# A change to a kernel

A Trainium2 kernel in raw Bass. Each change is traced through the code before it is run; then its result is given, and at the end why.

## The inputs

From the reference program:

~~~python
D_MODEL = 1024
BATCH = 1
SEQ = 128
DEPTH = 2
DEC_BATCH = 1
DEC_SEQ = 512
PAST_LEN = 128
GRID_W = 64
H_A = 4
DK_A = 128
DV_A = 128
CONV_K = 3
CHUNK = 64
H_B = 4
DQK_B = 64
DV_B = 2 * DQK_B
H_C = 8
NOPE_C = 128
ROPE_C = 64
V_C = 128
Q_LORA = 384
KV_LORA = 256
D_FF = 2816
N_EXPERTS = 8
TOP_K = 2
D_FF_EXPERT = 1408
ROPE_BASE = 10000.0
Q_BLOCK = 128
EPS = 1e-6
EVEN_IN_SIZES = (H_A * DK_A, H_A * DK_A, H_A * DV_A, H_A * DV_A, H_A, H_A, H_A, H_A,
                 H_B * 2 * DQK_B, H_B * 2 * DQK_B, H_B * DV_B)
EVEN_IN = sum(EVEN_IN_SIZES)
ODD_IN = Q_LORA + KV_LORA + ROPE_C
kernel_name = 'hybrid_deltanet_diffattn_mla_dit_step'
f32 = jnp.float32
~~~

The reference program's inputs, by name, type and shape:

~~~text
x_prompt: float32 [1, 128, 1024]
x_sample: float32 [1, 512, 1024]
state_delta: float32 [1, 1, 2, 4, 128, 128]
cache_diff_k: float32 [1, 1, 4, 128, 128]
cache_diff_v: float32 [1, 1, 4, 128, 128]
cache_mla_ckv: float32 [1, 1, 128, 256]
cache_mla_krope: float32 [1, 1, 128, 64]
c: float32 [1, 1024]
c_ctx: float32 [1024]
mod_w: float32 [2, 1024, 6144]
mod_b: float32 [2, 6144]
norm_mix: float32 [2, 1024]
norm_ffn: float32 [2, 1024]
final_norm: float32 [1024]
ev_w_in: float32 [1, 1024, 3600]
ev_conv_w: float32 [1, 3, 1536]
ev_a_log: float32 [1, 2, 4]
ev_dt_bias: float32 [1, 2, 4]
ev_onorm: float32 [1, 128]
ev_lambda: float32 [1, 4, 64]
ev_subln: float32 [1, 128]
ev_w_out: float32 [1, 1024, 1024]
ffn_w_gu: float32 [1, 1024, 5632]
ffn_w_down: float32 [1, 2816, 1024]
od_w_in: float32 [1, 1024, 704]
od_q_norm: float32 [1, 384]
od_kv_norm: float32 [1, 256]
od_w_uq: float32 [1, 384, 1536]
od_w_ukv: float32 [1, 256, 2048]
od_w_out: float32 [1, 1024, 1024]
moe_router: float32 [1, 1024, 8]
moe_w_gu: float32 [1, 8, 1024, 2816]
moe_w_down: float32 [1, 8, 1408, 1024]
~~~

## The kernel

This version passes the check below. Parts that the changes do not touch are left out, as marked.

~~~python
from contextlib import ExitStack
import numpy as np
import concourse.bass as bass
from concourse import mybir
ALU = mybir.AluOpType
ACT = mybir.ActivationFunctionType
AX = mybir.AxisListType
F32 = mybir.dt.float32
U32 = mybir.dt.uint32
I32 = mybir.dt.int32
F32R = mybir.dt.float32r
P = 128
D = 1024
KD = D // P
# ... lines 15 to 18 left out
NT = T // P
HT = T // 2
# ... lines 21 to 26 left out
NE = 8
EC = 1408 // P
# ... lines 29 to 38 left out
IT = 2 * P
ITEMS = (2 * T + NE * (IT - 1)) // IT
# ... lines 41 to 44 left out
C_ID, C_ONE, C_TRI, C_NEG, C_LVL, C_ROT = 0, 128, 256, 512, 768, 768 + LEVELS * 256
C_IOTA = C_ROT + 128
C_EPS = C_IOTA + IT
# ... lines 48 to 51 left out
S_NORM, S_MODB, S_CONV = 0, 40, 136
# ... lines 53 to 56 left out
        self.slots, self.used, self.stages = slots, [0] * slots, {}
    def plan(self, stage, each, turns=1):
# ... lines 59 to 61 left out
    def use(self, stage, j, turn=0):
        before, per, _, _ = self.stages[stage]
        s = j % self.slots
        return s, turn * per[s] + before[s] + j // self.slots
class Steps:
    def __init__(self, eng, sem):
        self.eng, self.sem, self.n, self.off = eng, sem, 0, 0
# ... lines 69 to 73 left out
    def then(self, ins):
        self.did(ins)
        self.sync()
# ... lines 77 to 81 left out
def spread(ap, axis, n):
    v = ap.unsqueeze(axis)
    shape = list(v.shape)
    shape[axis] = n
    return v.broadcast_to(shape)
# ... lines 87 to 99 left out
def program(nc, I, O):
    with ExitStack() as ctx:
        def sb(name, shape, dt=F32):
            return ctx.enter_context(nc.sbuf_tensor(name, shape, dt))
        def sem(name):
            return ctx.enter_context(nc.semaphore(name))
        with ExitStack() as plain:
            cst = plain.enter_context(nc.sbuf_tensor("cst", [P, CST], F32))
            wring = plain.enter_context(nc.sbuf_tensor("wring", [P, WS, WB], F32))
            hT = plain.enter_context(nc.sbuf_tensor("hT", [P, KD, T], F32))
            tmp = plain.enter_context(nc.sbuf_tensor("tmp", [P, KD * T], F32))
            arena = plain.enter_context(nc.sbuf_tensor("arena", [P, 25600], F32))
# ... lines 112 to 126 left out
        modcol = sb("modcol", [P, 12 * 16])
        modA = sb("modA", [P, 4, KD, 2])
        rstd = sb("rstd", [P, T])
        gates_sb = sb("gates_sb", [P, 5 * 16])
        dsm = sb("dsm", [P, 7, 2, NT, H])
        att = sb("att", [P, 16])
        slot_i = att[:, 0:2 * NT].bitcast(I32).rearrange("p (a t) -> p a t", a=2)
        osd = sb("osd", [P, NT * H])
        item_expert = sb("item_expert", [1, I_WHERE + 2 * TURNS], I32)
        slot_of = sb("slot_of", [P, 2, NT])
        z_dram, x_dram = (nc.dram_tensor(n, (2, NB, B32 * B32), F32, kind="Internal").ap() for n in ("tri_blocks", "inv_blocks"))
        swap_dram = nc.dram_tensor("swap", (4, 2, ROPE, T), F32, kind="Internal").ap()
        rows_dram = nc.dram_tensor("rows", ((ITEMS + 1) * IT, D), F32, kind="Internal").ap()
        tokw = dsm[:, 0, :, :, 0]
        ps = ctx.enter_context(nc.psum_tensor("ps", [P, 4, 1024], F32))
        def pair(slot, n=HT):
            return ps[:, slot, :].rearrange("p (b n) -> p b n", b=2)[:, :, 0:n]
        ident, ones = cst[:, C_ID:C_ID + P], cst[:, C_ONE:C_ONE + P]
# ... lines 145 to 147 left out
        eps = cst[:, C_EPS:C_EPS + 1]
        cos, sin = cossin[:, 0, :], cossin[:, 1, :]
        def chunks(base, n, width):
            return arena[:, base:base + n * width].rearrange("p (n w) -> p n w", n=n)
# ... lines 152 to 155 left out
        xc = xT[:, :].rearrange("p (k t) -> p k t", k=KD)
# ... lines 157 to 161 left out
        zeros = arena[:, 24064:25088]
# ... lines 163 to 184 left out
        hhi, hlo = exact(0, NT, D), exact(5120, NT, D)
        whi = [exact(10240, 3, WB)[:, s, :] for s in range(3)] + [exact(0, 3, WB)[:, s, :] for s in range(3)]
        ahi, alo = exact(16384, EC, IT), exact(19200, EC, IT)
        sel = exact(22016, NT, IT)
# ... lines 189 to 195 stand in the diff
                    + [exact(FC * T, 2, T)[:, k, :] for k in range(2)])
        dhi = exact((FC + 2) * T, 4, LK * P)
# ... lines 198 to 224 left out
        ps_full = [sem(f"ps_full{s}") for s in range(4)]
        ps_free = [sem(f"ps_free{s}") for s in range(4)]
# ... lines 227 to 251 left out
            sem(n) for n in ("eo_hi_ready", "eo_lo_ready", "eo_whi_ready", "eo_wlo_ready"))
# ... lines 253 to 261 stand in the diff
            sem(n) for n in ("dhi_ready", "dlo_ready", "lead_ready", "left_ready", "left_pool_ready"))
# ... lines 263 to 272 left out
        kv_out, state_out, mla_out, y_out = (sem(n) for n in ("kv_out", "state_out", "mla_out", "y_out"))
        astep = Steps(nc.scalar, act_step)
        R = Ring(4)
# ... lines 276 to 295 left out
        NORM_AT = {t: 4 * i for i, t in enumerate(t for tiles in NORMED for t in tiles)}
# ... lines 297 to 302 stand in the diff
                ("cum", 1, 1), ("tri", len(TRI), 1), ("scan", len(STEP), 1), ("eo", len(EO), 1),
# ... lines 304 to 314 stand in the diff
                return *R_end.use(stage, j, turn), end_full, end_free
            return *R.use(stage, j, turn), ps_full, ps_free
        def filled(last, stage, j, turn=0):
            s, _, written, _ = slot_use(stage, j, turn)
            last.then_inc(written[s], 1)
        def freed(last, stage, j, turn=0):
            s, _, _, free = slot_use(stage, j, turn)
            last.then_inc(free[s], 1)
        def take(stage, j, turn=0):
            s, n, _, free = slot_use(stage, j, turn)
            if not (isinstance(n, int) and n == 0):
                nc.tensor.wait_ge(free[s], n)
            return s
        def full(eng, stage, j, turn=0):
            s, n, written, _ = slot_use(stage, j, turn)
            eng.wait_ge(written[s], n + 1)
            return s
        def done(eng, stage, j, turn=0):
            s, n, _, free = slot_use(stage, j, turn)
            eng.wait_ge(free[s], n + 1)
        loads = {
# ... lines 336 to 347 left out
            "oi": (I["w_oi"], WB, 3, 1, lambda j: ("oi", 2 * j + 1)),
            "uqn": (I["w_uq"][0:2], 1536, 2, 1, lambda j: ("uqn", 4 * j + 3)),
            "uqr": (I["w_uq"][2:3], 1536, 1, 1, lambda j: ("uqr", uq_order.index(("P", 3)))),
# ... lines 351 to 357 stand in the diff
                 for turn in range(turns) for j in range(each)]
        place = {what: i for i, what in enumerate(order)}
        def wuse(stage, j, turn=0):
# ... lines 361 to 367 left out
        def block(stage, j, turn=0):
            s, n = wuse(stage, j, turn)
            nc.tensor.wait_ge(w_full[s], 16 * (n + 1))
            return wring[:, s, :]
        def load(sync, stage, j, turn=0, expert=0):
            dram, size, each, _, _ = loads[stage]
# ... lines 374 to 392 left out
        def kn_lo(c):
            if c < 6:
                s, _ = wuse("oo", c // 2 % 2, c // 4)
                return wring_x[:, s, c % 2 * TK:(c % 2 + 1) * TK]
            base = (23808, 19968)[c - 6]
            return arena_x[:, base:base + TK]
        def load_stage(sync, stage):
# ... lines 400 to 407 stand in the diff
                    if stage == "mod2":
# ... lines 409 to 437 left out
        def load_moe(sync, j, turn, expert):
# ... lines 439 to 446 left out
            else:
                sync.wait_ge(w_used, (turn - 1) * 2 + (j - 1))
            if j < EC:
                src, size = I["w_mgu"][bass.ds(expert * EC + j, 1), :, :], WB
            else:
                half, part = (j - EC) // 3, (j - EC) % 3
# ... lines 453 to 455 left out
        def load_items(sync):
# ... lines 457 to 461 left out
            with sync.Fori(0, ITEMS) as turn:
                with sync.If(turn < n):
# ... lines 464 to 466 left out
                    sync.wait_ge(rows_dma, 16 * 2 * NT)
                    full(sync, "moe", at("xt3"), turn - 1)
                    sync.dma_start(xt, rows_dram[bass.ds((turn + 1) * IT, IT), :].rearrange("(m p) c -> p m c", p=P)
                                   ).then_inc(x_rows_in, 16)
                    for j in range(EC, EC + 6):
                        load_moe(sync, j, turn, e)
# ... lines 473 to 487 stand in the diff
            return nc.tensor.matmul(out, lhsT, rhs, start=first, stop=last)
        def pe_linear(stage, j, turn, weights, source, n=HT, h_base=None):
# ... lines 490 to 497 left out
            last.then_inc(ps_full[s], 1)
            return s
        def pe_first(stage, chunks_, h_base):
            weights, slots = [cols(block(stage, c // 2), KD, 256, c % 2) for c in range(chunks_)], []
            for k in range(KD):
                nc.tensor.wait_ge(h_ready, h_base + k + 1)
                for c in range(chunks_):
# ... lines 505 to 509 left out
                    if k == KD - 1:
                        last.then_inc(ps_full[slots[c]], 1)
# ... lines 512 to 632 left out
        def act_colnorm(act, stage, groups, base, scale, squared=False):
# ... lines 634 to 856 left out
                        done(nc.tensor, stage, at[("turn", i, 0)])
# ... lines 858 to 935 left out
        def act_oohi(act, n, part):
            s, use = wuse("oo", n % 2, n // 2)
# ... lines 938 to 940 left out
        def dve_oolo(dve, n, part):
            dve.wait_ge(oohi_ready, 2 * n + part + 1)
            s, _ = wuse("oo", n % 2, n // 2)
# ... lines 944 to 962 left out
        def pe_oo():
            for n in range(4):
                s_w, _ = wuse("oo", n % 2, n // 2)
# ... lines 966 to 986 left out
        def step(*what):
            return STEP.index(what)
        def heads_of(d):
# ... lines 990 to 995 stand in the diff
            full(pool, "obn", H - 1)
# ... lines 997 to 1007 left out
            nc.gpsimd.tensor_tensor(diag, diag, ident, ALU.add).then_inc(diag_ready, 1)
            for t in range(NT):
                pool.wait_ge(e_out, t + 1)
                for d in range(2):
                    nc.gpsimd.tensor_tensor(quad(DTs[:, t, :])[:, d, :, :], quad(dE[t % 2])[:, d, :, :],
                                            spread(beta[:, d, t, :], 2, P), ALU.mult).then_inc(eb_ready, 1)
# ... lines 1014 to 1021 left out
            pool.wait_ge(x_init, 1)
            substitute(nc.gpsimd, st, 1)
# ... lines 1024 to 1030 stand in the diff
                        if t:
                            full(pool, "tri", prod("T1", t - 1, lv, d))
                        mask = cst[:, C_LVL + (lv * 2 + d) * P:C_LVL + (lv * 2 + d + 1) * P]
                        nc.gpsimd.tensor_tensor(quad(dC[n])[:, d, :, :], quad(DTs[:, t, :])[:, d, :, :],
                                                spread(mask, 1, H), ALU.mult).then_inc(cm_ready[n], 1)
            pool.wait_ge(xt_ready, 2 * NT)
            pool.dma_start(Sst[1], I["state"]).then_inc(state_in, 16)
        def substitute(eng, st, d):
            order = "p (r c) -> p r c" if d else "p (c r) -> p r c"
            L, X = (ap.rearrange(order, r=B32) for ap in (zin[d], xin[d]))
            for k in range(B32 - 1):
                rest, n = B32 - 1 - k, k + 1
                part = ztmp[d][:, 0:rest * n].rearrange("p (r c) -> p r c", r=rest)
# ... lines 1044 to 1050 left out
        def pe_delta():
# ... lines 1052 to 1056 left out
            mm(ps[:, s, 40:80], ones, g_.rearrange("p d t h -> p (d t h)"), True, True).then_inc(ps_full[s], 1)
# ... lines 1058 to 1136 left out
        def act_mod_b(act, stage, j, b):
            s, n = full(act, stage, j), MOD_FIRST + b
            for i in range(2):
                last = nc.scalar.activation(modcol[:, n * 4 + 2 * i:n * 4 + 2 * i + 2], ps[:, s, 2 * i:2 * i + 2], ACT.Identity,
                                            bias=wsm[:, S_MODB + n * 2 + i:S_MODB + n * 2 + i + 1])
# ... lines 1142 to 1198 left out
        def act_turned(act, t):
            s = full(act, "tri", prod("turn", t))
            nc.scalar.activation(dD, ps[:, s, :], ACT.Copy).then_inc(ps_free[s], 1)
        def dve_delta(dve, st):
            s = full(dve, "cum", 0)
            nc.vector.tensor_copy(dsm[:, 2:4, :, :, :].rearrange("p i d t h -> p (i d t h)"), ps[:, s, 0:80]
                                  ).then_inc(ps_free[s], 1)
            done(dve, "cum", 0)
# ... lines 1207 to 1213 stand in the diff
                    last = nc.vector.tensor_tensor(E[:, d, :, :], quad(ps[:, s, :])[:, d, :, :],
                                                   spread(gcum[:, d, t, :], 2, P), ALU.subtract)
# ... lines 1216 to 1707 left out
        UP = [("uqn", 0), ("uqn", 1), ("uqr", 0), ("kn", 0), ("vv", 0)]
# ... lines 1709 to 1813 left out
        def act_odd_qkv(act):
# ... lines 1815 to 1821 left out
            for c in range(4):
# ... lines 1823 to 1825 left out
                nc.scalar.activation(qraw[:, c % 2, :].rearrange("p (b n) -> p b n", b=2), pair(s), ACT.Copy,
                                     scale=scale).then_inc(ps_free[s], 1)
# ... lines 1828 to 1831 left out
        def dve_odd(dve, st):
# ... lines 1833 to 1839 left out
            for c in range(HC):
                dve.wait_ge(qkhi_ready, c + 1)
                s, _ = R.use("uqn", c)
# ... lines 1843 to 1864 left out
            for c in range(HC):
                dve.wait_ge(qkhi_ready, HC + c + 1)
                if c == 7:
                    dve.wait_ge(rope_lo_ready, 5)
                    dve.wait_ge(mla_out, 32)
                s, _ = R.use("kn", c)
# ... lines 1871 to 1880 left out
        rt = gates_sb[:, 0:NT * NE].rearrange("p (t e) -> p t e", e=NE)
# ... lines 1882 to 1884 left out
        cnt, tiles_e, bigs, smalls, to_big, to_small, big1, small1, in_big, in_first, at_small, d_second, d_first, at_second = (
            tmp[:, MISC + 528 + 8 * i:MISC + 536 + 8 * i] for i in range(14))
        place3, who3 = (tmp[:, MISC + 640 + 24 * i:MISC + 664 + 24 * i] for i in range(2))
        match = tmp[:, MISC + 690:MISC + 690 + (ITEMS + 1) * 3 * NE].rearrange("p (i e) -> p i e", e=3 * NE)
        base = rows8(0)
# ... lines 1890 to 1913 stand in the diff
                mm(ps[:, s, d * NE:NT * NE], ones, ohs[:, 0:(NT - d) * NE], False, d == NT - 1)
# ... lines 1915 to 1929 stand in the diff
            for t in range(NT):
                st.then(nc.vector.max_index(topi[:, t, :], top[:, t, :], rt[:, t, :]))
            nc.vector.tensor_copy(topf, topi)
            nc.vector.tensor_tensor(tw, top[:, :, 1], top[:, :, 0], ALU.subtract).then_inc(top_ready, 1)
# ... lines 1934 to 1939 left out
            dve.wait_ge(top_exp, 1)
# ... lines 1941 to 1955 stand in the diff
            st.then(nc.vector.tensor_scalar(bigs, cnt, float(P), None, ALU.is_gt))
            st.then(nc.vector.scalar_tensor_tensor(bigs, cnt, float(P + IT), bigs, ALU.is_gt, ALU.add))
            nc.vector.tensor_tensor(smalls, tiles_e, bigs, ALU.subtract)
# ... lines 1959 to 1982 left out
            nc.vector.tensor_copy(item_expert[0:1, 0:ITEMS + 1], whof[0:1, :]).then_inc(items_ready, 1)
# ... lines 1984 to 1995 left out
            st.then(nc.vector.tensor_tensor(prd, prd, spread(d_first, 1, NT), ALU.mult))
            st.then(nc.vector.tensor_tensor(base, base, pos, ALU.add))
            st.then(nc.vector.tensor_tensor(pos, base, prd, ALU.add))
# ... lines 1999 to 2006 stand in the diff
            st.then(last)
            for t in range(NT):
                last = nc.vector.scalar_tensor_tensor(sel[:, t, :], iota, slot_of[:, 1, t:t + 1],
# ... lines 2010 to 2013 left out
        def act_whi(act, b, i):
            s, n = wuse("moe", b, i)
            act.wait_ge(w_full[s], 16 * (n + 1))
            if b >= WS + 1:
                full(act, "moe", ITEM.index(f"gu{b - WS - 1}"), i)
            elif b in (0, 1, 5):
                full(act, "moe", ITEM.index("dn0"), i - 1)
            elif b in (3, 4):
                full(act, "moe", ITEM.index("dn1"), i - 1)
            elif not isinstance(i, int):
                act.wait_ge(w_used, (i - 1) * 2 + 1)
            nc.scalar.activation(whi[b % 6][:, 0:wsize(b)], wslot[s][:, 0:wsize(b)], ACT.Copy).then_inc(whi_ready, 1)
# ... lines 2026 to 2033 left out
        def pe_wlo(b, i):
# ... lines 2035 to 2038 left out
            return wslot_x[wuse("moe", b, i)[0]]
        def xpart(part, k):
# ... lines 2041 to 2054 stand in the diff
                                 ).then_inc(ps_free[s], 1)
        def pe_item(i, tiles):
            at = ITEM.index
            def turned(j):
                done(nc.tensor, "moe", at(f"gu{j}"), i)
# ... lines 2060 to 2062 left out
                last.then_inc(ps_full[s], 1)
            done(nc.tensor, "moe", at("xt3"), i - 1)
            for j in range(EC):
# ... lines 2066 to 2076 left out
                last.then_inc(ps_full[s], 1)
# ... lines 2078 to 2080 left out
            for half in range(2):
# ... lines 2082 to 2084 left out
                for b in range(3):
                    blk, ks = EC + 3 * half + b, range(4 * b, min(4 * b + 4, EC))
                    if half == 0:
                        done(nc.tensor, "moe", at(f"tr{ks[-1]}"), i)
# ... lines 2089 to 2101 left out
                    if half == 1 and b < 2:
                        last.then_inc(w_used, 1)
                last.then_inc(ps_full[s], 1)
        def pe_place(at):
            return nc.tensor.value_load(item_expert[0:1, bass.ds(at + I_WHERE, 1)], min_val=0, max_val=ITEMS - 1)
        def pe_turn_x(i):
            nc.tensor.wait_ge(x_rows_in, i * 16 + 16)
            for q in range(4):
                s = take("moe", ITEM.index(f"xt{q}"), i)
                for k in range(2):
                    for m in range(2):
                        last = nc.tensor.transpose(ps[:, s, k * IT + m * P:k * IT + (m + 1) * P],
# ... lines 2114 to 2125 stand in the diff
                with nc.tensor.If(turn < n_small):
# ... lines 2127 to 2143 stand in the diff
                with act.If(i < n):
                    for j in range(EC):
# ... lines 2146 to 2150 left out
                        nc.scalar.activation(sgE[:, j % 2, :, :], pair(s, P), ACT.Silu).then_inc(silu_ready, 1)
# ... lines 2152 to 2155 left out
                    act_whi(act, EC + 3, i)
                    act_ahi(act, EC - 1, i)
# ... lines 2158 to 2168 stand in the diff
        def dve_xlo(dve, q, i):
            dve.wait_ge(xhi_ready, i * 4 + (q + 1))
            s, _ = R.use("moe", ITEM.index(f"xt{q}"), i)
            nc.vector.tensor_tensor(xg[:, q, 1, :], ps[:, s, 0:2 * IT], xg[:, q, 0, :].bitcast(F32), ALU.subtract
                                    ).then_inc(ps_free[s], 1)
        def act_ahi(act, j, i):
            s = full(act, "moe", ITEM.index(f"tr{j}"), i)
            nc.scalar.activation(ahi[:, j, :], ps[:, s, 0:IT], ACT.Copy).then_inc(ahi_ready, 1)
        def dve_alo(dve, j, i):
            dve.wait_ge(ahi_ready, i * EC + (j + 1))
            s, _ = R.use("moe", ITEM.index(f"tr{j}"), i)
# ... lines 2180 to 2192 stand in the diff
                        out=rows_dram, out_offset=bass.IndirectOffsetOnAxis(ap=slot_i[:, a, t:t + 1], axis=0),
                        in_=hrow[t], in_offset=None).then_inc(rows_dma, 16)
        def pool_moe(pool):
            n = items_of(pool)
            with pool.Fori(0, ITEMS) as i:
# ... lines 2198 to 2215 stand in the diff
            n = items_of(dve)
            with dve.Fori(0, ITEMS) as i:
                with dve.If(i < n):
                    for j in range(EC):
# ... lines 2220 to 2226 left out
                        s, _ = R.use("moe", at(f"gu{j}"), i)
# ... lines 2228 to 2240 left out
                    dve_xlo(dve, 2, i)
                    dve_xlo(dve, 3, i)
# ... lines 2243 to 2309 stand in the diff
            for t in range(NT):
                sync.wait_ge(out_ready, t + 1)
                sync.dma_start(y[:, :, tile(t)], hT[:, :, tile(t)]).then_inc(y_out, 16)
# ... lines 2313 to 2315 left out
        def _(sync):
            sync.dma_start(wsm[:, :], I["wsm"]).then_inc(consts_in, 16)
            sync.dma_start(cst[:, 0:C_COLS], I["cst"]).then_inc(consts_in, 16)
            sync.dma_start(lam_in[:, :], I["lam"]).then_inc(consts_in, 16)
            sync.dma_start(cossin[:, :, :], I["cossin"]).then_inc(consts_in, 16)
            sync.dma_start(xT[:, :], I["x"]).then_inc(x_in, 16)
# ... lines 2322 to 2328 left out
        def _(pool):
# ... lines 2330 to 2332 left out
            nc.gpsimd.memset(zeros, 0.0).then_inc(rows_zero, 1)
            pool.dma_start(kT[:, :, T:TK], I["ck"]).then_inc(caches_in, 16)
            pool.dma_start(vB[:, NT, :], I["cv"]).then_inc(caches_in, 16)
# ... lines 2336 to 2362 left out
        def _(act):
            act.wait_ge(consts_in, 16 * 4)
            nc.scalar.activation(csilu[:, :], wsm[:, S_C:S_C + 16], ACT.Silu).then_inc(csilu_ready, 1)
            for i in range(2):
                s = full(act, "lam", i)
                nc.scalar.activation(lam_e[:, i:i + 1], ps[:, s, 0:1], ACT.Exp).then_inc(ps_free[s], 1)
# ... lines 2369 to 2389 left out
            act_odd_qkv(act)
# ... lines 2391 to 2396 stand in the diff
            act.preload_act_table_set(LOG_EXP)
            act_fin(act)
        @block_.vector
        def _(dve):
# ... lines 2401 to 2443 left out
        def _(pe):
# ... lines 2445 to 2486 left out
    ident = _np.eye(P)
    before = (i[:, None] <= i[None, :]).astype(_np.float64)
# ... lines 2489 to 2504 left out
    half = ROPE // 2
# ... lines 2506 to 2553 left out
    I = {n[3:]: nc.dram_tensor(n, a.shape, F32, kind="ExternalInput").ap() for n, a in arrays.items()}
# ... lines 2555 to 2566 left out
~~~

## The check

Each version is built for the chip and then run in the instruction-level simulator with its race detector on. The run must end, and the outputs must be finite and agree with the reference within bounds. A version can fail by a data race, a semaphore race, a deadlock, NaN or inf, wrong values, a read of memory that it has not written, or a refusal by the build. The simulator fills memory that was never written with NaN and refuses most reads of bytes that still belong to an earlier tile.

## Change 1, to the kernel above

~~~diff
--- before.py
+++ after.py
@@ -189,7 +189,7 @@
         hrow = [tmp[:, t * D:(t + 1) * D] for t in range(4)] + [arena[:, 23296:24320]]
         yrow = [tmp[:, h * 1024:(h + 1) * 1024].rearrange("p (m n) -> p m n", m=2) for h in range(2)]
         xt = tmp[:, 2048:4096].rearrange("p (m c) -> p m c", m=2)
-        yg = chunks(0, 2 * NT, D)
+        yg = [chunks(5120, 2 * NT, 512), chunks(0, 2 * NT, 512)]
         xg = hT_x[:, 0:4096].rearrange("p (q r n) -> p q r n", q=4, r=2)
         act_x = exact(0, FC, T)
         act_lead = ([fh[i][:, k, :] for i in range(2) for k in range(KD)] + [exact(21504, 4, T)[:, k, :] for k in range(4)]
@@ -253,9 +253,10 @@
         top_ready, top_exp = sem("top_ready"), sem("top_exp")
         hhi_ready, oh_ready, items_ready, sel_ready, silu_ready = (
             sem(n) for n in ("hhi_ready", "oh_ready", "items_ready", "sel_ready", "silu_ready"))
-        hrow_ready, slot_ready, rows_dma, y_rows_out, rows_back, x_rows_in, xhi_ready, w_used = (
-            sem(n) for n in ("hrow_ready", "slot_ready", "rows_dma", "y_rows_out", "rows_back", "x_rows_in", "xhi_ready", "w_used"))
-        yg_in = [sem(f"yg_in{t}") for t in range(NT)]
+        slot_ready, rows_dma, rows_back, x_rows_in, xhi_ready, w_used = (
+            sem(n) for n in ("slot_ready", "rows_dma", "rows_back", "x_rows_in", "xhi_ready", "w_used"))
+        y_out_rows = [sem(f"y_out_rows{half}") for half in range(2)]
+        yg_in = [[sem(f"yg_in{half}_{t}") for t in range(NT)] for half in range(2)]
         ya_ready, yc_ready, fsq_ready, out_ready = (
             sem(n) for n in ("ya_ready", "yc_ready", "fsq_ready", "out_ready"))
         dhi_ready, dlo_ready, lead_ready, left_ready, left_pool_ready = (
@@ -297,6 +298,7 @@
         SCAN = [(0, 0), (1, 4), (2, 3), (3, 2), (4, 1)]
         ITEM = (["gu0", "gu1"] + [x for j in range(2, EC) for x in (f"gu{j}", f"tr{j - 2}")]
                 + [f"tr{EC - 2}", "dn0", f"tr{EC - 1}"] + [f"xt{q}" for q in range(4)] + ["dn1"])
+        RT = ["lg", ("ht", 0), "lt", ("ht", 1), "cnt", ("ht", 2), ("ht", 3), ("ht", 4)]
         for stage, each, turns in (
                 ("lam", 2, 1), ("norm0", 1, 1), ("mod", 4, MOD_FIRST // 2), ("qkv", 12, 1), ("z", 4, 1), ("gat", 1, 1),
                 ("qk", 16, 1), ("l2", 8, 1), ("vb", NT, 1), ("att0", len(plan_b), 1), ("obn", H, 1),
@@ -304,11 +306,12 @@
                 ("norm1", 1, 1), ("fgu", 2 * FC, 1), ("fdn", 2, 4),
                 ("norm2", 1, 1), ("oi", 7, 1), ("mlan", 2, 1), ("uqn", HC, 1), ("uqr", 8, 1), ("kn", HC, 1),
                 ("vv", NT + 1, 1), ("att1", len(plan_c), 1), ("oo", 4, 2),
-                ("norm3", 1, 1), ("rt", 3, 1), ("ht", NT, 1), ("cnt", 1, 1), ("moe0", 4, 1),
+                ("norm3", 1, 1), ("rt", len(RT), 1), ("moe0", 4, 1),
                 ("moe", len(ITEM), ITEMS)):
             R.plan(stage, each, turns)
         R_end = Ring(4)
-        FIN = ["fx0"] + [x for t in range(1, NT) for x in (f"fx{t}", f"fn{t - 1}")] + [f"fn{NT - 1}"]
+        FIN = [("x", 0, t) for t in range(NT)] + [("x", 1, 0)]
+        FIN += [x for t in range(1, NT) for x in (("x", 1, t), ("n", 1, t - 1))] + [("n", 1, NT - 1)]
         R_end.plan("fin", len(FIN))
         def slot_use(stage, j, turn=0):
             if stage in R_end.stages:
@@ -351,7 +354,7 @@
             "kn": (I["w_ukv"][0:1], WB, 1, 1, lambda j: ("kn", HC - 1)),
             "vv": (I["w_ukv"][1:2], WB, 1, 1, lambda j: ("vv", NT)),
             "oo": (I["w_oo"], WB, 2, 2, lambda j: ("oo", 2 * j + 1)),
-            "rt": (I["w_rt"], 64, 1, 1, lambda j: ("rt", 2)),
+            "rt": (I["w_rt"], 64, 1, 1, lambda j: ("rt", RT.index("lg"))),
             "moe": (None, WB, EC + 6, ITEMS, None),
         }
         order = [(stage, j, turn) for stage, (_, _, each, turns, _) in loads.items() if stage != "moe"
@@ -400,8 +403,10 @@
             each, turns = loads[stage][2:4]
             if stage == "mod2":
                 sync.wait_ge(rows_zero, 1)
-                sync.dma_start(rows_dram[IT:(ITEMS + 1) * IT, :].rearrange("(m p) c -> p m c", p=P),
-                               spread(zeros, 1, 2 * ITEMS)).then_inc(y_rows_out, 16)
+                for half in range(2):
+                    a = IT + half * ITEMS * P
+                    sync.dma_start(rows_dram[a:a + ITEMS * P, :].rearrange("(m p) c -> p m c", p=P),
+                                   spread(zeros, 1, ITEMS)).then_inc(y_out_rows[half], 16)
             for turn in range(turns):
                 for j in range(each):
                     load(sync, stage, j, turn)
@@ -473,15 +478,13 @@
                     e = expert_of(sync, turn + 1)
                     for j in (0, 1, 5):
                         load_moe(sync, j, turn + 1, e)
-                    store_y(sync, 0, turn)
                     for j in (2, 3, 4):
                         load_moe(sync, j, turn + 1, e)
-                    store_y(sync, 1, turn)
-        def store_y(sync, half, turn):
-            done(sync, "moe", ITEM.index(f"dn{half}"), turn)
-            sync.dma_start(
+        def store_y(act, half, turn):
+            done(act, "moe", ITEM.index(f"dn{half}"), turn)
+            act.dma_start(
                 rows_dram[bass.ds(turn * IT, IT), half * 512:(half + 1) * 512].rearrange("(m p) c -> p m c", p=P),
-                yrow[half]).then_inc(y_rows_out, 16)
+                yrow[half]).then_inc(y_out_rows[half], 16)
         def expert_of(sync, item):
             return sync.value_load(item_expert[0:1, bass.ds(item, 1)], min_val=0, max_val=NE - 1)
         def mm(out, lhsT, rhs, first, last):
@@ -990,6 +993,9 @@
             return [slice((d * H + h) * P, (d * H + h + 1) * P) for h in range(H)]
         def bank(s):
             return [ps[:, s, h * P:(h + 1) * P] for h in range(H)]
+        def rows_cleared(eng):
+            for half in range(2):
+                eng.wait_ge(y_out_rows[half], 16)
         def pool_delta(pool):
             st = Steps(pool, pool_step)
             pool.wait_ge(g_ready, 1)
@@ -1024,7 +1030,7 @@
             pool.dma_start(x_dram[1, :, :], xin[1]).then_inc(x_out[1], 16)
             bring_back(pool, 1)
             pool.wait_ge(x_ready[0], 1)
-            pool.wait_ge(y_rows_out, 16)
+            rows_cleared(pool)
             for t in range(NT):
                 for n, lv in enumerate((5, 6)):
                     for d in range(2):
@@ -1207,7 +1213,7 @@
             nc.vector.tensor_tensor(ed, glast, gcum, ALU.subtract).then_inc(decay_in, 1)
             dve.wait_ge(kv_out, 32)
             dve.wait_ge(cn_out, 8 + H)
-            dve.wait_ge(y_rows_out, 16)
+            rows_cleared(dve)
             def exponents(t):
                 s, E = full(dve, "tri", prod("grow", t)), quad(dE[t % 2])
                 for d in range(2):
@@ -1890,24 +1896,24 @@
         sgE, actf = (expf[:, i * 512:(i + 1) * 512].rearrange("p (b m s) -> p b m s", b=2, m=2) for i in range(2))
         POOLS = (0, 1, 4, 7, 10, 13)
         whof = tmp[:, MISC + 1004:MISC + 1004 + ITEMS + 1]
-        def logits(s, t):
-            return ps[:, s, t % 2 * 512:t % 2 * 512 + NE]
+        logT = rstd[0:NE, :]
         def pe_router():
-            w, slots = block("rt", 0), [take("rt", i) for i in range(3)]
+            w, s = block("rt", 0), take("rt", RT.index("lg"))
             for k in range(KD):
                 nc.tensor.wait_ge(h_ready, 24 + k + 1)
-                for t in range(NT):
-                    last = mm(logits(slots[t // 2], t), hT[:, k, t * P:(t + 1) * P], w[:, k * NE:(k + 1) * NE],
+                for half in range(2):
+                    last = mm(pair(s)[0:NE, half, :], w[:, k * NE:(k + 1) * NE], hT[:, k, half * HT:(half + 1) * HT],
                               k == 0, k == KD - 1)
-                    if k == KD - 1 and t in (1, 3, 4):
-                        filled(last, "rt", t // 2)
+            filled(last, "rt", RT.index("lg"))
+            pe_rows(0)
+            done(nc.tensor, "rt", RT.index("lg"))
+            s = take("rt", RT.index("lt"))
             for t in range(NT):
-                s = take("ht", t)
-                for k in range(KD):
-                    last = nc.tensor.transpose(ps[:, s, k * P:(k + 1) * P], hT[:, k, t * P:(t + 1) * P], ident)
-                last.then_inc(ps_full[s], 1)
+                last = nc.tensor.transpose(ps[:, s, t * NE:(t + 1) * NE], logT[:, t * P:(t + 1) * P], ident[0:NE, 0:NE])
+            filled(last, "rt", RT.index("lt"))
+            pe_rows(1)
             nc.tensor.wait_ge(oh_ready, 1)
-            s = take("cnt", 0)
+            s = take("rt", RT.index("cnt"))
             ohs = oh.rearrange("p t e -> p (t e)")
             mm(ps[:, s, 0:NT * NE], tri[0], ohs, True, False)
             for d in range(1, NT):
@@ -1915,15 +1921,18 @@
             for u in range(NT):
                 last = mm(ps[:, s, NT * NE:(NT + 1) * NE], ones, oh[:, u, :], u == 0, u == NT - 1)
             last.then_inc(ps_full[s], 1)
+            for t in range(2, NT):
+                pe_rows(t)
+        def pe_rows(t):
+            s = take("rt", RT.index(("ht", t)))
+            for k in range(KD):
+                last = nc.tensor.transpose(ps[:, s, k * P:(k + 1) * P], hT[:, k, t * P:(t + 1) * P], ident)
+            last.then_inc(ps_full[s], 1)
         def dve_router(dve, st):
             dve.wait_ge(mla_out, 32)
-            for t in range(NT):
-                s = full(dve, "rt", t // 2)
-                last = nc.vector.tensor_copy(gates_sb[:, t * NE:(t + 1) * NE], logits(s, t))
-                if t in (1, 3, 4):
-                    freed(last, "rt", t // 2)
-            for i in range(3):
-                done(dve, "rt", i)
+            s = full(dve, "rt", RT.index("lt"))
+            freed(nc.vector.tensor_copy(gates_sb[:, 0:NT * NE], ps[:, s, 0:NT * NE]), "rt", RT.index("lt"))
+            done(dve, "rt", RT.index("lt"))
             for t in range(NT):
                 last = nc.vector.max(top[:, t, :], rt[:, t, :])
             st.then(last)
@@ -1941,15 +1950,12 @@
             st.then(nc.vector.tensor_scalar(tokw[:, 1, :], tw, 1.0, None, ALU.add))
             st.then(nc.vector.reciprocal(tokw[:, 0, :], tokw[:, 1, :]))
             st.then(nc.vector.tensor_tensor(tokw[:, 1, :], tw, tokw[:, 0, :], ALU.mult))
-            for t in range(NT):
-                dve.wait_ge(hhi_ready, t + 1)
-                s, _ = R.use("ht", t)
-                nc.vector.tensor_tensor(hlo[:, t, :], ps[:, s, :], hhi[:, t, :].bitcast(F32), ALU.subtract
-                                        ).then_inc(ps_free[s], 1)
-            s = full(dve, "cnt", 0)
+            for t in range(2):
+                dve_hlo(dve, t)
+            s = full(dve, "rt", RT.index("cnt"))
             nc.vector.tensor_copy(pos, ps[:, s, 0:NT * NE].rearrange("p (t e) -> p t e", e=NE))
             nc.vector.tensor_copy(cnt, ps[:, s, NT * NE:(NT + 1) * NE]).then_inc(ps_free[s], 1)
-            done(dve, "cnt", 0)
+            done(dve, "rt", RT.index("cnt"))
             st.then(nc.vector.tensor_scalar(tiles_e, cnt, 0.0, None, ALU.is_gt))
             for m in range(1, -(-T // IT)):
                 st.then(nc.vector.scalar_tensor_tensor(tiles_e, cnt, float(m * IT), tiles_e, ALU.is_gt, ALU.add))
@@ -1999,8 +2005,15 @@
             for i, o in enumerate((oh1, oh2)):
                 st.then(nc.vector.tensor_tensor(prd, pos, o, ALU.mult))
                 st.then(nc.vector.tensor_reduce(slot_of[:, i, :], prd, AX.X, ALU.add))
+            nc.vector.tensor_copy(slot_i[:, :, :], slot_of[:, :, :]).then_inc(slot_ready, 1)
             dve_select(st)
-            nc.vector.tensor_copy(slot_i[:, :, :], slot_of[:, :, :]).then_inc(slot_ready, 1)
+            for t in range(2, NT):
+                dve_hlo(dve, t)
+        def dve_hlo(dve, t):
+            dve.wait_ge(hhi_ready, t + 1)
+            s, _ = R.use("rt", RT.index(("ht", t)))
+            nc.vector.tensor_tensor(hlo[:, t, :], ps[:, s, :], hhi[:, t, :].bitcast(F32), ALU.subtract
+                                    ).then_inc(ps_free[s], 1)
         def dve_select(st):
             for t in range(NT):
                 last = nc.vector.tensor_scalar(sel[:, t, :], iota, slot_of[:, 0, t:t + 1], None, ALU.is_equal)
@@ -2041,14 +2054,20 @@
             return xg[:, k // 2, part, (k % 2) * IT:(k % 2 + 1) * IT]
         def pe_gather(stage, base, turn):
             nc.tensor.wait_ge(sel_ready, 1)
-            for q in range(4):
-                s = take(stage, base + q, turn)
-                for part, x in enumerate((hhi, hlo)):
+            nc.tensor.wait_ge(hhi_ready, NT)
+            slots = []
+            for part, x in enumerate((hhi, hlo)):
+                if part:
+                    done(nc.tensor, "rt", RT.index(("ht", NT - 1)))
+                for q in range(4):
+                    if not part:
+                        slots.append(take(stage, base + q, turn))
                     for k in range(2):
                         for t in range(NT):
-                            last = mm(ps[:, s, part * 512 + k * IT:part * 512 + (k + 1) * IT],
+                            last = mm(ps[:, slots[q], part * 512 + k * IT:part * 512 + (k + 1) * IT],
                                       x[:, t, (2 * q + k) * P:(2 * q + k + 1) * P], sel[:, t, :], t == 0, t == NT - 1)
-                last.then_inc(ps_full[s], 1)
+                    if part:
+                        last.then_inc(ps_full[slots[q]], 1)
         def act_gathered(act, stage, j, q, turn):
             s = full(act, stage, j, turn)
             nc.scalar.activation(xg[:, q, :, :].rearrange("p r n -> p (r n)"), ps[:, s, :], ACT.Copy
@@ -2114,12 +2133,11 @@
                                                    xt[:, m, (2 * q + k) * P:(2 * q + k + 1) * P], ident)
                 last.then_inc(ps_full[s], 1)
         def pe_moe():
-            done(nc.tensor, "ht", NT - 1)
-            pe_gather("moe0", 0, 0)
-            done(nc.tensor, "moe0", 3)
             n = items_of(nc.tensor)
             n_big = nc.tensor.value_load(item_expert[0:1, I_BIG:I_BIG + 1], min_val=0, max_val=TURNS)
             n_small = nc.tensor.value_load(item_expert[0:1, I_SMALL:I_SMALL + 1], min_val=0, max_val=TURNS)
+            pe_gather("moe0", 0, 0)
+            done(nc.tensor, "moe0", 3)
             with nc.Fori(0, TURNS, engines=(mybir.EngineType.PE,), hint_back_edge=True) as turn:
                 with nc.tensor.If(turn < n_big):
                     pe_item(pe_place(turn), 2)
@@ -2127,17 +2145,25 @@
                     pe_item(pe_place(turn + TURNS), 1)
             for j in range(len(ITEM) - 4, len(ITEM)):
                 done(nc.tensor, "moe", j, n - 1)
+        def act_logits(act):
+            s = full(act, "rt", RT.index("lg"))
+            freed(nc.scalar.activation(logT.rearrange("p (b n) -> p b n", b=2), pair(s)[0:NE, :, :], ACT.Copy
+                                       ), "rt", RT.index("lg"))
+            act.wait_ge(mla_out, 32)
+            for t in range(2):
+                act_rows(act, t)
+        def act_rows(act, t):
+            s = full(act, "rt", RT.index(("ht", t)))
+            nc.scalar.activation(hhi[:, t, :], ps[:, s, :], ACT.Copy)
+            nc.scalar.activation(hrow[t], ps[:, s, :], ACT.Copy).then_inc(hhi_ready, 1)
         def act_moe(act):
             at = ITEM.index
-            act.wait_ge(mla_out, 32)
-            for t in range(NT):
-                s = full(act, "ht", t)
-                nc.scalar.activation(hhi[:, t, :], ps[:, s, :], ACT.Copy).then_inc(hhi_ready, 1)
+            for t in range(2, NT):
+                act_rows(act, t)
             for b in range(3):
                 act_whi(act, b, 0)
             for q in range(4):
                 act_gathered(act, "moe0", q, q, 0)
-            act.wait_ge(hrow_ready, NT)
             act.preload_act_table(ACT.Silu)
             n = items_of(act)
             with act.Fori(0, ITEMS) as i:
@@ -2158,11 +2184,14 @@
                     act_whi(act, EC + 4, i)
                     act_xhi(act, 0, i)
                     act_xhi(act, 1, i)
+                    store_y(act, 0, i)
                     act_whi(act, EC + 5, i)
                     act_xhi(act, 2, i)
                     act_xhi(act, 3, i)
-                    for b in range(3):
+                    for b in range(2):
                         act_whi(act, b, i + 1)
+                    store_y(act, 1, i)
+                    act_whi(act, 2, i + 1)
         def act_xhi(act, q, i):
             s = full(act, "moe", ITEM.index(f"xt{q}"), i)
             nc.scalar.activation(xg[:, q, 0, :], ps[:, s, 0:2 * IT], ACT.Copy).then_inc(xhi_ready, 1)
@@ -2180,13 +2209,9 @@
             nc.vector.tensor_tensor(alo[:, j, :], ps[:, s, 0:IT], ahi[:, j, :].bitcast(F32), ALU.subtract
                                     ).then_inc(ps_free[s], 1)
         def pool_rows(pool):
-            for t in range(NT):
-                done(pool, "ht", t)
-                nc.gpsimd.tensor_tensor(hrow[t], hhi[:, t, :].bitcast(F32), hlo[:, t, :].bitcast(F32), ALU.add
-                                        ).then_inc(hrow_ready, 1)
-            pool.wait_ge(hrow_ready, NT)
+            pool.wait_ge(hhi_ready, NT)
             pool.wait_ge(slot_ready, 1)
-            pool.wait_ge(y_rows_out, 16)
+            rows_cleared(pool)
             for t in range(NT):
                 for a in range(2):
                     pool.indirect_dma_start(
@@ -2198,18 +2223,20 @@
                 with pool.If(i < n):
                     for b in POOLS:
                         write_wlo(pool, b, i, wlo_pool_ready)
-            pool.wait_ge(y_rows_out, n * 32 + 16)
-            nc.gpsimd.tensor_tensor(att[:, 12:13], eps, eps, ALU.subtract).then_inc(rows_back, 1)
-            pool.wait_ge(rows_back, 1)
-            for t in range(NT):
-                for a in range(2):
-                    pool.indirect_dma_start(
-                        out=yg[:, 2 * t + a, :], out_offset=None, in_=rows_dram,
-                        in_offset=bass.IndirectOffsetOnAxis(ap=slot_i[:, a, t:t + 1], axis=0)).then_inc(yg_in[t], 16)
+            for half in range(2):
+                pool.wait_ge(y_out_rows[half], n * 16 + 16)
+                nc.gpsimd.tensor_tensor(att[:, 12:13], eps, eps, ALU.subtract).then_inc(rows_back, 1)
+                pool.wait_ge(rows_back, half + 1)
+                for t in range(NT):
+                    for a in range(2):
+                        pool.indirect_dma_start(
+                            out=yg[half][:, 2 * t + a, :], out_offset=None, in_=rows_dram[:, half * 512:(half + 1) * 512],
+                            in_offset=bass.IndirectOffsetOnAxis(ap=slot_i[:, a, t:t + 1], axis=0)
+                            ).then_inc(yg_in[half][t], 16)
         def dve_y(dve, half, i):
             s = full(dve, "moe", ITEM.index(f"dn{half}"), i)
             dve.wait_ge(rows_dma, 16 * 2 * NT)
-            dve.wait_ge(y_rows_out, i * 32 + 16)
+            dve.wait_ge(y_out_rows[half], i * 16 + 16)
             nc.vector.tensor_copy(yrow[half], ps[:, s, :].rearrange("p (m n) -> p m n", m=2)).then_inc(ps_free[s], 1)
         def dve_moe(dve):
             at = ITEM.index
@@ -2243,67 +2270,76 @@
                     dve_y(dve, 1, i)
         def tile(t):
             return slice(t * P, (t + 1) * P)
-        fsq = [tmp[:, b * D:(b + 1) * D].rearrange("p (k c) -> p k c", k=KD) for b in range(2)]
+        KH = KD // 2
+        def fsq(half, t):
+            base = t % 2 * 512 if half else 2048 + t * 512
+            return tmp[:, base:base + 512].rearrange("p (k c) -> p k c", k=KH)
         def act_fin(act):
             at = FIN.index
-            def weigh(t):
-                act.wait_ge(yg_in[t], 32)
-                nc.scalar.activation(yg[:, 2 * t, :], yg[:, 2 * t, :], ACT.Copy, scale=tokw[:, 0, t:t + 1]
+            def weigh(half, t):
+                act.wait_ge(yg_in[half][t], 32)
+                nc.scalar.activation(yg[half][:, 2 * t, :], yg[half][:, 2 * t, :], ACT.Copy, scale=tokw[:, 0, t:t + 1]
                                      ).then_inc(ya_ready, 1)
-            weigh(0)
-            weigh(1)
-            for t in range(NT):
-                done(act, "fin", at(f"fx{t}"))
-                if t >= 2:
-                    full(act, "fin", at(f"fn{t - 2}"))
-                nc.scalar.activation(fsq[t % 2], xc[:, :, tile(t)], ACT.Square).then_inc(fsq_ready, 1)
-                if t + 2 < NT:
-                    weigh(t + 2)
-                s = full(act, "fin", at(f"fn{t}"))
-                astep.then(nc.scalar.activation(rstd[:, tile(t)], ps[:, s, 0:P], ACT.Ln, bias=eps, scale=1.0 / D))
-                freed(nc.scalar.activation(rstd[:, tile(t)], rstd[:, tile(t)], ACT.Exp, scale=-0.5),
-                      "fin", at(f"fn{t}"))
+            for half in range(2):
+                weigh(half, 0)
+                weigh(half, 1)
+                for t in range(NT):
+                    done(act, "fin", at(("x", half, t)))
+                    if half and t >= 2:
+                        full(act, "fin", at(("n", 1, t - 2)))
+                    nc.scalar.activation(fsq(half, t), xc[:, half * KH:(half + 1) * KH, tile(t)], ACT.Square
+                                         ).then_inc(fsq_ready, 1)
+                    if t + 2 < NT:
+                        weigh(half, t + 2)
+                    if half:
+                        s = full(act, "fin", at(("n", 1, t)))
+                        astep.then(nc.scalar.activation(rstd[:, tile(t)], ps[:, s, 0:P], ACT.Ln, bias=eps, scale=1.0 / D))
+                        freed(nc.scalar.activation(rstd[:, tile(t)], rstd[:, tile(t)], ACT.Exp, scale=-0.5),
+                              "fin", at(("n", 1, t)))
         def pe_fin():
-            for what in FIN:
-                t, s = int(what[2:]), take("fin", FIN.index(what))
-                if what[:2] == "fx":
-                    nc.tensor.wait_ge(yc_ready, t + 1)
-                    for k in range(KD):
-                        last = nc.tensor.transpose(ps[:, s, k * P:(k + 1) * P], yg[:, 2 * t, k * P:(k + 1) * P], ident)
+            for what, half, t in FIN:
+                s = take("fin", FIN.index((what, half, t)))
+                if what == "x":
+                    nc.tensor.wait_ge(yc_ready, half * NT + t + 1)
+                    for k in range(KH):
+                        last = nc.tensor.transpose(ps[:, s, k * P:(k + 1) * P], yg[half][:, 2 * t, k * P:(k + 1) * P], ident)
                 else:
-                    nc.tensor.wait_ge(fsq_ready, t + 1)
-                    for k in range(KD):
-                        last = mm(ps[:, s, 0:P], ones, fsq[t % 2][:, k, :], k == 0, k == KD - 1)
-                filled(last, "fin", FIN.index(what))
+                    for part in range(2):
+                        nc.tensor.wait_ge(fsq_ready, part * NT + t + 1)
+                        for k in range(KH):
+                            last = mm(ps[:, s, 0:P], ones, fsq(part, t)[:, k, :], part + k == 0, part == 1 and k == KH - 1)
+                filled(last, "fin", FIN.index((what, half, t)))
         def dve_fin(dve):
             at = FIN.index
-            def add(t):
-                dve.wait_ge(ya_ready, t + 1)
-                nc.vector.scalar_tensor_tensor(yg[:, 2 * t, :], yg[:, 2 * t + 1, :], tokw[:, 1, t:t + 1],
-                                               yg[:, 2 * t, :], ALU.mult, ALU.add).then_inc(yc_ready, 1)
+            def add(half, t):
+                dve.wait_ge(ya_ready, half * NT + t + 1)
+                nc.vector.scalar_tensor_tensor(yg[half][:, 2 * t, :], yg[half][:, 2 * t + 1, :], tokw[:, 1, t:t + 1],
+                                               yg[half][:, 2 * t, :], ALU.mult, ALU.add).then_inc(yc_ready, 1)
             def scale_out(t):
-                done(dve, "fin", at(f"fn{t}"))
+                done(dve, "fin", at(("n", 1, t)))
                 for k in range(KD):
                     last = nc.vector.scalar_tensor_tensor(hT[:, k, tile(t)], xc[:, k, tile(t)],
                                                           wsm[:, S_NORM + 32 + k:S_NORM + 33 + k], rstd[:, tile(t)],
                                                           ALU.mult, ALU.mult)
                 last.then_inc(out_ready, 1)
-            add(0)
-            for t in range(NT):
-                if t + 1 < NT:
-                    add(t + 1)
-                s = full(dve, "fin", at(f"fx{t}"))
-                grp = min(t, 1)
-                for k in range(KD):
-                    last = nc.vector.scalar_tensor_tensor(
-                        xc[:, k, tile(t)], ps[:, s, k * P:(k + 1) * P],
-                        modcol[:, 11 * 16 + 2 * k + grp:11 * 16 + 2 * k + grp + 1], xc[:, k, tile(t)],
-                        ALU.mult, ALU.add)
-                freed(last, "fin", at(f"fx{t}"))
-                if t:
-                    done(dve, "fin", at(f"fx{t - 1}"))
-                    scale_out(t - 1)
-            done(dve, "fin", at(f"fx{NT - 1}"))
+            for half in range(2):
+                add(half, 0)
+                for t in range(NT):
+                    if t + 1 < NT:
+                        add(half, t + 1)
+                    s = full(dve, "fin", at(("x", half, t)))
+                    grp = min(t, 1)
+                    for k in range(KH):
+                        f = half * KH + k
+                        last = nc.vector.scalar_tensor_tensor(
+                            xc[:, f, tile(t)], ps[:, s, k * P:(k + 1) * P],
+                            modcol[:, 11 * 16 + 2 * f + grp:11 * 16 + 2 * f + grp + 1], xc[:, f, tile(t)],
+                            ALU.mult, ALU.add)
+                    freed(last, "fin", at(("x", half, t)))
+                    if half and t:
+                        done(dve, "fin", at(("x", 1, t - 1)))
+                        scale_out(t - 1)
+            done(dve, "fin", at(("x", 1, NT - 1)))
             scale_out(NT - 1)
         def sync_fin(sync):
             y = O["y"].rearrange("p (k t) -> p k t", k=KD)
@@ -2391,6 +2427,7 @@
             att1[2](act)
             act_late_oo(act)
             act_norm(act, 3, lambda a, k: done(a, "oo", k % 4, k // 4))
+            act_logits(act)
             act.wait_ge(top_ready, 1)
             nc.scalar.activation(tw, tw, ACT.Exp).then_inc(top_exp, 1)
             act_moe(act)
~~~

### Trace

1. Hunks in order.
 - `yg` becomes two [P,10,512] chunk lists at arena 5120 and 0.
 - Semaphores: `hrow_ready` and `y_rows_out` go; `y_out_rows[2]` and `yg_in[2][5]` arrive.
 - `RT` merges rt/ht/cnt into one 8-entry stage; `FIN` is now tuples.
 - The rt load's release tag becomes "lg".
 - Zeroing of `rows_dram` is split into two DMAs.
 - `store_y` moves from SP to ACT.
 - `rows_cleared` is used in pool_delta, dve_delta and pool_rows.
 - Router logits are computed transposed, into `logT = rstd[0:NE]`, and transposed back.
 - `pe_rows`, `dve_hlo`, `act_rows` split the row work; ACT now writes `hrow`.
 - slot_i is written before the select.
 - `pe_gather` runs part-major.
 - Pool gathers results by column half.
 - The final stage runs by halves, with new `fsq` addresses.

2. `yg` against arena tenants. WB holds KD·256 = 2048 floats, since `exact(10240, 3, WB)` must end at 16384, where ahi starts. So WB = 2048 is the fit, and whi[3..5] occupy 0..6144. Half 0 of the down product uses blocks 11, 12, 13, that is whi[5], whi[0], whi[1]; half 1 uses 14, 15, 16, that is whi[2], whi[3], whi[4]. yg[0] covers 5120..10240 and overlaps only whi[5] (4096..6144). Does half 0 arrive too early? Pool waits `y_out_rows[0] >= n*16+16`, whose last store follows `done(act, "moe", dn0)`, which follows dve_y(0), which follows PE's dn0. whi[5] is finished then. The tail `act_whi` calls write whi[0..2] only. yg[1] at 0..5120 waits for dn1. Closed by those waits.

3. Zeroing. ITEMS = (1280 + 2040)//256 = 12, with T = 640. Half 0 covers rows 256..1791, half 1 rows 1792..3327; (ITEMS+1)·IT = 3328. Each semaphore stands at 16. `rows_cleared` waits for both. dve_y(half, i) wants i·16+16: at i=0, 16 from zeroing; at i=5, 96 after five stores; at i=n-1, n·16. Only one DMA per semaphore can be outstanding at any such wait, so partial increments of two DMAs cannot mix, which is the hazard the Trainium skill's DMA page names. Both zeroing DMAs finish before pool scatters, and stores come after `rows_dma`.

4. Can the store on ACT deadlock? ACT order: whi EC+4, xhi 0, xhi 1, store 0, whi EC+5, xhi 2, xhi 3, whi 0 and 1 of i+1, store 1, whi 2. Store 0 needs dve_y(0). On DVE, dve_xlo(2) and (3) stand directly before `dve_y(dve, 1, i)` at the end of the body, so dve_y(0) comes earlier than xlo 2 (it is in the omitted lines 2228 to 2240; xlo 0 and 1, if they stand before it, ACT has already fed). Store 1 needs dve_y(1), after xlo 3, after xhi 3, issued before. dn1 needs whi EC+5, also issued before. whi 0 and 1 of i+1 wait on dn0 of i and on SP loads that no longer stand behind a store. whi 2 waits w_used ≥ 2i+1, raised by PE inside dn1. No cycle is visible.

5. Removing SP's waits: do loads 2, 3, 4 of turn+1 lose protection? They formerly followed SP's `done` on dn0. The printed part has its own `wait_ge(w_used, (turn - 1) * 2 + (j - 1))`; w_used rises in half 1, which PE runs after dn0. The remaining branches are omitted and cannot be judged. For rows, the store at turn·IT and the xt read at (turn+1)·IT are different rows; the later store to those rows follows PE's use of xt, which waited `x_rows_in`.

6. Router ring. Slots: lg 0, ht0 1, lt 2, ht1 3, cnt 0, ht2 1, ht3 2, ht4 3. lg writes [8,320] in each bank of slot 0, one group per bank, so the start flags do not interfere. lhsT is [128,8], rhs [128,320], both legal. ACT copies to logT and frees; PE waits `done` for lg, then transposes [8,128] with ident[0:8,0:8] into [128,8]. logT takes bytes of rstd; PE's fill came after all `h_ready`, so the norm's h is complete. The final stage rewrites rstd much later.

7. Progress through the router. PE: lg, ht0, lt, ht1, wait oh, cnt, ht2, ht3, ht4. ACT: logits, rows 0, rows 1, wait top_ready, exp, rows 2..4. DVE: lt, top, top_exp, hlo 0, hlo 1, cnt, later select, hlo 2..4. Question: does ht2 (slot 1) wait for something behind cnt? It needs hlo 0, which DVE runs before `full` of cnt. ht3 needs lt freed, ht4 needs hlo 1. ACT's rows 1 needs ht1, which PE issues before the oh wait. Where oh_ready is raised is omitted; whether before or after the exp, ACT's exp depends on nothing after oh, so no cycle forms unless it stands after cnt, and cnt's own wait makes that impossible in the passing version too, whose DVE read cnt after hlo.

8. hrow. It is written by ACT from the same PSUM tile, and `hhi_ready` is on the second activation; ACT is strict FIFO in the skill and the increment fires on completion. DVE reads that slot only after hhi_ready, so ACT and DVE do not share the bank at once. Pool waits hhi_ready 5 before scattering. tmp 0..4096: MISC+1004+13 must fit 5120, so MISC ≤ 4103; with hrow ending at 4096 the scratch lies past it if MISC ≥ 4096, whose line is omitted. hrow[4] at 23296..24320 overlaps zeros (24064) and kn_lo (23808..). The zeroing is waited by pool and DVE in the delta stage; kn_lo is read by PE before norm3. Both precede the ht4 fill.

9. The dropped `hrow_ready` wait on ACT kept whi[3..5] off hhi while pool read it. Pool no longer reads hhi or hlo. PE's reads end before ACT's moe0 drains. Closed by act_gathered's `full`.

10. pe_gather. All part-0 groups go into bank 0 of each slot, then `done` ht4 proves every hlo, then part 1 into bank 1, and the increment sits on the last. Taking slots 1..3 needs ht2..ht4 freed by DVE, which needs only ACT rows. Two k groups per bank run one after the other, so clearing bits costs nothing. slot_i is copied after `st.then` completed slot_of; select only reads slot_of.

11. Half gather while store 1 may be in flight: gather 0 reads columns 0..511 and the store writes 512..1023, disjoint. The source is `rows_dram[:, half * 512:(half + 1) * 512]`, a column slice with row pitch 1024 and, for half 1, start 512. Does the indirect DMA accept it and keep the pitch? The Trainium skill does not say; this stays an open builder question. rows_back counts 1 then 2, matching `half + 1`.

12. Final stage. FIN has 15 entries: x0 uses slots 0,1,2,3,0; x(1,0) slot 1; x(1,1) 2; n0 3; x(1,2) 0; n1 1; x(1,3) 2; n2 3; x(1,4) 0; n3 1; n4 2. Trip half 1, t=0: DVE adds 0 and 1 and consumes x(1,0); ACT squares (fsq 6), weighs 2, waits n0; PE does x(1,1) with yc 7, then n0 with fsq 1 and 6. DVE at t=1 wants ya 8, raised by that weigh. At t=4, scale_out(3) waits n3, which PE issues after x(1,4), whose add DVE did at t=3. It ends with n4. No cycle.

13. fsq addresses. Half 0: 2048+512t, up to 4608, over xt and possibly dead router scratch; ACT has passed xhi 3 of the last item, so xt is consumed. Half 1: 0..1024 = yrow[0], whose store pool awaited before yg_in. Reuse at t ≥ 2 waits n(t-2). n accumulates 8 matmuls, `part + k == 0` starting and part 1, k=3 stopping. xc tiles of half 0 are ordered before scale_out through fsq and n. modcol uses f = half·4+k, matching the old index.

14. Weighing: no printed line yields a certain fault. The riskiest new access is the early gather into yg[0] over whi[5], closed by `pool.wait_ge(y_out_rows[half], n * 16 + 16)`. What remains is the column-sliced indirect source, which a builder check might refuse, and omitted load_moe branches. The forecast is a pass.

Verdict before the run: it passes the check (chance of passing: 69 in 100).

### Result

The version was refused by the build.

~~~text
AssertionError: indirect_dma_start: the indexed AP [[1024, 3328], [1, 512]] (in_ when in_offset is given, out when out_offset is given) must be contiguous. The chip reads each indexed row at base + index * (product of the sizes after the offset axis) and ignores the AP's strides. Index a contiguous view instead, for example flatten the tensor and multiply the indices by the real row stride.
  line 2593, in kernel: program(nc, I, O)
  line 2364, in program: @block_.gpsimd
  line 2394, in _: pool_moe(pool)
  line 2232, in pool_moe: pool.indirect_dma_start(
~~~

## Trying a fix

Step 11 asked this question; the message answers no. Its [[1024, 3328], [1, 512]] is the column slice of `rows_dram` at line 2232; half 1 slips alike. Each half needs contiguous 512-wide rows. One result tensor per half supplies them, keeps `slot_i` unchanged and separates early gathers from late stores.

~~~diff
--- before.py
+++ after.py
@@ -138,4 +138,5 @@
         swap_dram = nc.dram_tensor("swap", (4, 2, ROPE, T), F32, kind="Internal").ap()
         rows_dram = nc.dram_tensor("rows", ((ITEMS + 1) * IT, D), F32, kind="Internal").ap()
+        y_dram = [nc.dram_tensor(f"y_rows{half}", ((ITEMS + 1) * IT, 512), F32, kind="Internal").ap() for half in range(2)]
         tokw = dsm[:, 0, :, :, 0]
         ps = ctx.enter_context(nc.psum_tensor("ps", [P, 4, 1024], F32))
@@ -484,5 +485,5 @@
             done(act, "moe", ITEM.index(f"dn{half}"), turn)
             act.dma_start(
-                rows_dram[bass.ds(turn * IT, IT), half * 512:(half + 1) * 512].rearrange("(m p) c -> p m c", p=P),
+                y_dram[half][bass.ds(turn * IT, IT), :].rearrange("(m p) c -> p m c", p=P),
                 yrow[half]).then_inc(y_out_rows[half], 16)
         def expert_of(sync, item):
@@ -2231,5 +2232,5 @@
                     for a in range(2):
                         pool.indirect_dma_start(
-                            out=yg[half][:, 2 * t + a, :], out_offset=None, in_=rows_dram[:, half * 512:(half + 1) * 512],
+                            out=yg[half][:, 2 * t + a, :], out_offset=None, in_=y_dram[half],
                             in_offset=bass.IndirectOffsetOnAxis(ap=slot_i[:, a, t:t + 1], axis=0)
                             ).then_inc(yg_in[half][t], 16)
~~~

Each gather now indexes a whole tensor of pitch 512, so the contiguity check holds and the same slot number finds the row its store wrote. The semaphores keep their counts, and `rows_dram` keeps its zeroed padding for `xt`. New risk: the result tensors are never zeroed, so an index outside the computed items would bring NaN. The refusal also stopped the build before later functions, where a second fault could hide; that weighs more than the patch. Chance of passing: 77 in 100.

The patched version passed the check.

The run confirms that the patched version builds and passes the simulator check; it was not run on a chip. The patch cures the addressing: each half is stored to and gathered from its own contiguous tensor, and the half gathers remain. It gives up no overlap, but takes two more DRAM tensors, whose unwritten rows are not zeroed. The other place to mend is the index: a flattened `rows_dram` with rescaled slot numbers.

## Why change 1 failed

The rule comes from the message: the chip takes an indexed row at base + index times the product of the sizes after the offset axis, and ignores strides. With that product 512, slot s would address base + s·512, while its row lies at base + s·1024.

Before the change, the gather indexed the whole of `rows_dram`, whose row size and row pitch are both D = 1024, so slot numbers gave the right address.

On a chip. The build refuses this version, so no program exists and nothing reaches a chip.

The trace in hindsight. Step 11 reached the exact operand and pitch but left it as "an open builder question". Step 14 named a refusal of this source as a remaining risk and still forecast a pass. Its statement that "no printed line yields a certain fault" is false, since the printed `in_=` line is the one refused. That weighing left unchecked whether an indexed access keeps a row pitch larger than its row. The printed code shows the mismatch: 512 columns are sliced from rows of D = 1024, while `slot_i` still counts full rows. The other indexed operands printed, `out=rows_dram` in the scatter and the old `in_=rows_dram`, are whole tensors, so among the printed ones this stride was new.

Step 2 also says that `yg[0]` overlaps "only whi[5]". It covers `hlo = exact(5120, NT, D)` exactly as well, and `yg[1]` covers `hhi`. Both are dead by then: PE's gather and DVE's subtractions precede the `moe0` drains, and the patched version passed with these addresses unchanged.

To carry over. When a change makes an indirect DMA index a view of a tensor, check that the view is contiguous. For a column slice, compare the row pitch with the product of the sizes after the offset axis; if they differ, the builder refuses it. Flattening to contiguous rows requires the indices to be rescaled too; a separate contiguous tensor for each slice keeps them.
